# A change to a kernel

A Trainium2 kernel in raw Bass. Each change is traced through the code before it is run; then its result is given, and at the end why.

## The inputs

From the reference program:

~~~python
D_MODEL = 1024
BATCH = 1
SEQ = 256
DEPTH = 2
N_META = 16
DN_HEADS = 4
DN_DK = 128
DN_DV = 128
DN_KEY = DN_HEADS * DN_DK
DN_VAL = DN_HEADS * DN_DV
CONV_W = 4
CHUNK = 64
SA_HEADS = 8
SA_DH = 64
SA_W = SA_HEADS * SA_DH
IDX_HEADS = 8
IDX_DH = 64
K_MAX = 256
Q_BLOCK = 128
ROPE_THETA = 10000.0
MIX_W = DN_VAL + SA_W
N_GROUPS = 4
EXP_PER_GROUP = 8
N_EXPERTS = N_GROUPS * EXP_PER_GROUP
TOP_K_IN_GROUP = 2
D_EXPERT = 256
DEEPNORM_ALPHA = (2.0 * DEPTH) ** 0.25
DEEPNORM_BETA = (8.0 * DEPTH) ** -0.25
SPLIT_SIZES = (DN_KEY, DN_KEY, DN_VAL, DN_VAL, DN_HEADS, DN_HEADS,
               SA_W, SA_W, SA_W, IDX_HEADS * IDX_DH, IDX_DH, IDX_HEADS)
SPLIT_POINTS = tuple(int(s) for s in np.cumsum(SPLIT_SIZES)[:-1])
D_IN_PROJ = int(sum(SPLIT_SIZES))
VALUE_COLS = (2, 8)
F32 = jnp.float32
MEM_LEN = 256
NSA_HEADS = 8
NSA_GROUPS = 2
NSA_HEAD_DIM = 64
CMP_BLOCK = 32
CMP_STRIDE = 16
CMP_HIDDEN = 4 * NSA_HEAD_DIM
SEL_BLOCK = 64
N_SEL = 16
WINDOW = 512
GLA_HEADS = 4
def setup_inputs(seed=0):
    out = dict(first_inputs(seed))
    for name, value in second_inputs(seed + 1).items():
        if name != "x":
            out[name + "_2"] = value
    return out
def setup_inputs(seed=0):
    import zlib
    import numpy as np
    out = dict(_drawn_inputs(seed))
    spreads = {}
    factors = {'dn_norm_g': 5.228,
     'b_grp': 5.007,
     'b_rtr': 4.242,
     'ln_mix_2': 5.64,
     'b_merge_2': 8.0,
     'nsa_q_norm_2': 8.0,
     'nsa_k_norm_2': 8.0,
     'cmp_pe_2': 29.596,
     'gla_b_gate_2': 8.0,
     'gla_norm_2': 8.0,
     'mem_norm_2': 8.0,
     'mem_q_norm_2': 8.0,
     'mem_k_norm_2': 8.0,
     'ln_mlp_2': 3.414}
    for name, (base, spread) in spreads.items():
        noise = np.random.default_rng([zlib.crc32(name.encode()), seed]).standard_normal(out[name].shape)
        drawn = base * np.exp(spread * noise) if base else spread * noise
        out[name] = jnp.asarray(drawn.astype(out[name].dtype))
    for name, factor in factors.items():
        out[name] = (out[name] * factor).astype(out[name].dtype)
    return out
~~~

## The kernel

This version passes the check below. Parts that the changes do not touch are left out, as marked.

~~~python
from contextlib import ExitStack
import numpy as np
import concourse.bass as bass
from concourse import mybir
F32 = mybir.dt.float32
I32 = mybir.dt.int32
ALU = mybir.AluOpType
ACT = mybir.ActivationFunctionType
AX = mybir.AxisListType
P = 128
HALF = P // 2
D = 1024
KT = D // P
DEPTH = 2
N_META = 16
SEQ = 256
T = SEQ + N_META
TILES = [(0, 16), (16, 128), (144, 128)]
# ... lines 19 to 26 left out
ALPHA = (2.0 * DEPTH) ** 0.25
# ... lines 28 to 38 left out
    def add(self, name, slot, dmas=1):
        before = self.last_in_slot[slot]
        self.in_slot[slot] += 16 * dmas
        self.chunks[name] = (slot, self.in_slot[slot], before)
        self.last_in_slot[slot] = name
# ... lines 44 to 47 left out
        before = self.chunks[name][2]
# ... lines 49 to 85 left out
def spare_products(nc, bank, stationary, moving, n):
    for _ in range(n):
        nc.tensor.matmul(bank[:, 0:512], stationary, moving, start=True, stop=True)
AHEAD = 3
def load_ahead(nc, m, A, l, chunks=range(AHEAD)):
# ... lines 91 to 112 left out
def projections(nc, m, l, A, S):
    w_in = A["w_in"].rearrange("l (k p) n -> l p k n", p=P)
    w_out = A["w_out"].rearrange("l (k p) n -> l p k n", p=P)
    W, ring, ps = m.W, m.ring, m.ps
# ... lines 117 to 134 left out
    def on_sync(sp):
        if l:
            load_params(nc, m, A, l, S["params_loaded"])
        else:
            load_ahead(nc, m, A, 0, (2,))
            m.constant.load(m.constant.others(["ident"]), m.constants_in)
        bc = m.rows
        sp.dma_start(bc[:, 0:4], A["a_log"].rearrange("l (a n) -> l a n", a=1)[l].to_broadcast([P, 4])).then_inc(S["rows_loaded"], 16)
# ... lines 143 to 148 stand in the diff
        def load(name):
# ... lines 150 to 153 left out
            done = ring.loaded[slot]
            w = W[:, slot, :].rearrange("p (k n) -> p k n", k=KT)
            if name[:3] == "out":
                c = int(name[3:])
                sp.dma_start(w, w_out[l, :, :, 512 * c:512 * c + 512]).then_inc(done, 16)
            elif name == "in8":
                sp.dma_start(w[:, :, 0:72], w_in[l, :, :, 4104:4176]).then_inc(done, 16)
                sp.dma_start(w[:, :, 72:80], w_in[l, :, :, 2048:2056]).then_inc(done, 16)
            else:
                c = int(name[2:])
                c0 = 512 * c + (8 if c >= 4 else 0)
                sp.dma_start(w[:, :, :], w_in[l, :, :, c0:c0 + 512]).then_inc(done, 16)
# ... lines 166 to 189 left out
    def on_tensor(pe):
        last_chunk = None
        for n, (kind, chunk, c0, idx) in enumerate(plan):
            if n == 2:
                pe.wait_ge(S["params_loaded"], 16 * 6)
                nc.tensor.transpose(ps[7][:, 0:81], m.prm[0:81, :], m.ident[0:81, 0:81]).then_inc(S["params_turned"], 1)
# ... lines 196 to 211 left out
            elif kind == "sv":
                t0, nt = TILES[idx]
# ... lines 214 to 216 left out
            else:
                rows = 80 if chunk == "in8" else P
# ... lines 219 to 224 left out
    def on_scalar(act):
# ... lines 226 to 232 left out
        for n, (kind, chunk, c0, idx) in enumerate(plan):
            if kind != "bai":
# ... lines 235 to 254 left out
                else:
                    nt = TILES[idx][1]
# ... lines 257 to 261 left out
    def on_vector(dve):
# ... lines 263 to 314 left out
def delta_rule(nc, m, S, ctx):
    ps = m.ps
    H = 4
    q4, k4, v4 = m.qkvT[:, 0:4, :], m.qkvT[:, 4:8, :], m.qkvT[:, 8:12, :]
    def sb(name, shape):
        return ctx.enter_context(nc.sbuf_tensor(f"{name}_{m.layer}", shape, F32))
# ... lines 321 to 334 left out
        masked, both = [sb(f"d{s}_{i}", [P, 2, H, HALF]) for i in range(10, 12)]
# ... lines 336 to 367 left out
    def on_tensor(pe):
        for j in range(8):
            yield norm_time(j)
            if j == 0 and m.layer == 0:
                pe.wait_ge(m.constants_in, m.n_constants)
            pe.wait_ge(S["d_squares"], j + 1)
            if j == 5:
                pe.wait_ge(S["params_copied"], 1)
            if j >= 6:
                pe.wait_ge(S["d_ln"], j - 5)
            nc.tensor.matmul(norm_bank(j)[:, 0:T], m.ones[:, :], sq[:, j, :], start=True, stop=True).then_inc(S["d_norms"], 1)
        streams = [chunk_on_tensor(pe, c, t0, n) for c, (t0, n) in enumerate(TILES)]
        yield from together(streams)
        yield DONE
        pe.wait_ge(S["d_state"], 3)
        for h in range(H):
            pe.wait_ge(S["d_osq"], h + 1)
            nc.tensor.matmul(ps[2 + h][:, 0:T], m.ones[:, :], sq[:, h, :], start=True, stop=True).then_inc(S["d_onorm"], 1)
# ... lines 386 to 479 left out
    def on_scalar(act):
        for j in range(8):
            yield 4.0 * j + 9.0
            act.wait_ge(S["conv_silu"], j + 1)
            nc.scalar.activation(sq[:, j, :], m.qkvT[:, j, :], ACT.Square).then_inc(S["d_squares"], 1)
        yield 55.95
        act.wait_ge(S["d_gin"], 1)
        nc.scalar.activation(gt[:, 0, :, :], m.bai[:, :, 0:4], ACT.Exp, scale=-1.0)
        nc.scalar.activation(gt[:, 1, 0, :], m.rows[:, 0:4], ACT.Exp)
        nc.scalar.activation(gt[:, 3, :, :], gt[:, 3, :, :], ACT.Exp, scale=-1.0)
        act.drain()
        nc.scalar.activation(gt[:, 3, :, :], gt[:, 3, :, :], ACT.Ln, bias=1.0).then_inc(S["d_gexp"], 1)
        for j in range(8):
            yield 56.0 + 0.3 * j
            act.wait_ge(S["d_norms"], j + 1)
            nc.scalar.activation(sq[:, j, :], norm_bank(j)[:, 0:T], ACT.Ln, bias=m.eps6[:, 0:1]).then_inc(S["d_ln"], 1)
        yield 59.0
        act.drain()
        nc.scalar.activation(sq[:, :, :], sq[:, :, :], ACT.Exp, scale=-0.5).then_inc(S["d_rnorm"], 1)
        yield from together([chunk_on_scalar(act, c, t0, n) for c, (t0, n) in enumerate(TILES)])
        yield DONE
        for h in range(H):
            nc.scalar.activation(sq[:, h, :], oT[:, h, :], ACT.Square).then_inc(S["d_osq"], 1)
        for h in range(H):
            act.wait_ge(S["d_onorm"], h + 1)
            nc.scalar.activation(sq[:, 4 + h, :], ps[2 + h][:, 0:T], ACT.Ln, bias=m.eps6[:, 0:1], scale=1.0 / P)
        act.drain()
        nc.scalar.activation(sq[:, 4:8, :], sq[:, 4:8, :], ACT.Exp, scale=-0.5).then_inc(S["d_ornorm"], 1)
    def chunk_on_scalar(act, c, t0, n):
# ... lines 509 to 521 left out
        w, rows = min(n, HALF), slice(0, n)
# ... lines 523 to 545 left out
        nc.scalar.activation(oT[:, :, t0:t0 + n], b4(b.lo, P, n), ACT.Copy)
        act.drain().then_inc(S["d_oT"], 1)
    def on_vector(dve):
# ... lines 549 to 555 stand in the diff
        for b in sets:
# ... lines 557 to 587 left out
    def chunk_on_vector(dve, c, t0, n):
# ... lines 589 to 616 left out
        w, rows = min(n, HALF), slice(0, n)
# ... lines 618 to 669 left out
def sparse_attention(nc, m, S, ctx):
    ps = m.ps
    NH = 8
    def sb(name, shape):
        return ctx.enter_context(nc.sbuf_tensor(f"{name}_{m.layer}", shape, F32))
# ... lines 675 to 678 left out
    bias = sb("s_bias", [P, 2, T])
# ... lines 680 to 700 left out
    def on_tensor(pe):
# ... lines 702 to 787 left out
    def on_scalar(act):
# ... lines 789 to 860 left out
    def on_vector(dve):
# ... lines 862 to 951 left out
    while any(o is not None for o in order):
# ... lines 953 to 955 left out
def mixers(nc, m, l, A, S):
    with ExitStack() as ctx:
# ... lines 958 to 960 left out
        with nc.Block() as block:
# ... lines 962 to 972 left out
                interleave(project[3](dve), linear[2](dve), sparse[2](dve))
# ... lines 974 to 1012 stand in the diff
        act.drain()
        nc.scalar.activation(m.core.n2_rstd[:, :], m.core.n2_rstd[:, :], ACT.Exp, scale=-0.5).then_inc(rstd, 1)
        for k in range(KT):
            act.wait_ge(scaled, k + 1)
            nc.scalar.activation(m.core.hT[:, k, :], m.core.hT[:, k, :], ACT.Identity, bias=m.core.prmT[:, 73 + k:74 + k]).then_inc(done, 1)
    def on_vector(dve):
        dve.wait_ge(rstd, 1)
        for k in range(KT):
            nc.vector.scalar_tensor_tensor(m.core.hT[:, k, :], m.core.hT[:, k, :], m.core.prmT[:, 65 + k:66 + k], m.core.n2_rstd[:, :], ALU.mult, ALU.mult).then_inc(scaled, 1)
# ... lines 1022 to 1027 left out
def mix_and_route(nc, m, l, A, S):
    W, ring, ps = m.W, m.ring, m.ps
# ... lines 1030 to 1038 stand in the diff
        x8 = sb("r_best", [P, 3, 40])
        ex = sb("r_exp_of", [P, 3, 5])
        col = sb("r_col", [P, 3, 6])
        both = sb("r_both", [P, 3, 32])
# ... lines 1043 to 1045 left out
        ended = sb("r_ended", [32, MAX_GROUPS * BLOCKS_GROUP])
        row = sb("r_row", [1, 80])
        lgT = sb("r_logitsT", [36, T])
# ... lines 1049 to 1055 stand in the diff
                def up(e):
                    w1, w3, _ = expert_weights(A, l, e)
# ... lines 1058 to 1065 left out
                for c, slot in ((0, 2), (1, 0)):
                    assert ring.chunks[f"out{c}"][0] == slot
                    sp.wait_ge(S["o_mm"], 4 * c + 4)
                    up(slot)
                    down(slot)
                    if c == 0:
                        for j in range(BLOCKS_GROUP):
# ... lines 1073 to 1082 stand in the diff
                        pe.wait_ge(*ring.arrived(f"out{c}"))
                    if n >= 4:
                        pe.wait_ge(S["o_added"], n - 3)
                    w = W[:, ring.chunks[f"out{c}"][0], :].rearrange("p (k n) -> p k n", k=KT)
# ... lines 1087 to 1118 stand in the diff
                for c, (t0, n) in enumerate(TILES):
                    mm = nc.tensor.matmul(ps[5][0:32, 0:1], both[0:n, c, :], m.ones[0:n, 0:1], start=(c == 0), stop=(c == 2))
                mm.then_inc(S["r_counts"], 1)
                for c, (t0, n) in enumerate(TILES):
                    for b in range(c + 1):
                        rows_b = TILES[b][1]
                        lhs = m.cum[0:n, :] if b == c else m.ones[0:rows_b, :]
                        mm = nc.tensor.matmul(ps[6][:, 32 * c:32 * c + 32], lhs, both[0:rows_b, b, :], start=(b == 0), stop=(b == c))
                mm.then_inc(S["r_ranks"], 1)
                spare_products(nc, ps[4], m.ones[:, :], m.causal[:, 0:2, 0:256], 1)
                pe.wait_ge(S["r_nb"], 1)
                nc.tensor.matmul(ps[7][:, 0:32], nbx[:, :], m.before[:, :], start=True, stop=True)
                nc.tensor.matmul(ps[7][0:32, 32:33], m.before[:, :], blocks[:, 1:2], start=True, stop=True)
                nc.tensor.matmul(ps[7][0:1, 40:41], blocks[:, 1:2], m.ones[0:32, 0:1], start=True, stop=True).then_inc(S["r_starts"], 1)
                pe.wait_ge(S["r_rows_sb"], 6)
                gather(nc, m, S, pe, 1, halfway=table)
            @block.gpsimd
            def _(pool):
                nc.gpsimd.memset(m.rowsH[:, 0, :], 0.0)
                pool.drain().then_inc(S["r_padded"], 1)
                for name in MIXING1:
# ... lines 1140 to 1151 stand in the diff
                act.wait_ge(S["r_exp_in"], 1)
                nc.scalar.activation(ex[:, :, 0:5], ex[:, :, 0:5], ACT.Exp)
                act.drain().then_inc(S["r_exp"], 1)
                for q in range(4, 6):
# ... lines 1156 to 1167 stand in the diff
                                        m.rows[:, 8:44].unsqueeze(1).to_broadcast([P, 3, 36]), ALU.add)
# ... lines 1169 to 1171 left out
                def over(ap, n):
                    return ap.to_broadcast([P, 3, n])
# ... lines 1174 to 1208 left out
                dve.drain().then_inc(S["r_exp_in"], 1)
# ... lines 1210 to 1268 left out
def gather(nc, m, S, pe, count, halfway=None):
# ... lines 1270 to 1279 left out
def experts(nc, m, l, A, S):
    ring, ps = m.ring, m.ps
    NB_ROW = MAX_GROUPS * BLOCKS_GROUP
    G = BLOCKS_GROUP
    with ExitStack() as ctx:
        def sb(name, shape):
            return ctx.enter_context(nc.sbuf_tensor(f"{name}_{m.layer}", shape, F32))
# ... lines 1287 to 1291 left out
        hs = sb("e_hs", [P, KT, P])
# ... lines 1293 to 1298 left out
        mean, mean_sq = [used_up[:, (4 + j) * T:(5 + j) * T] for j in range(2)]
        y_mean = used_up[:, 6 * T:6 * T + P]
        y_sum = used_up[:, 6 * T + P:6 * T + P + 2]
        squares = m.mixT
# ... lines 1303 to 1307 left out
        core, mem_bank = m.core, (ps[4], ps[5], ps[4], ps[5])
# ... lines 1309 to 1311 left out
        SUMS = {name: i + 1 for i, name in enumerate(("total", "y", "01", "mean", "23", "45"))}
        def later(eng):
            return eng.value_load(m.table[0:1, G + NB_ROW:G + NB_ROW + 1], min_val=LEAST_GROUPS, max_val=MAX_GROUPS)
        with nc.Block() as block:
# ... lines 1316 to 1368 left out
            def _(pe):
# ... lines 1370 to 1458 left out
                pe.wait_ge(S["n2_sums"], SUMS["total"])
# ... lines 1460 to 1468 left out
                pe.wait_ge(S["n2_sums"], SUMS["y"])
# ... lines 1470 to 1498 left out
            @block.scalar
# ... lines 1500 to 1506 stand in the diff
                    nc.scalar.activation(sil[:, :], ps[2][:, 0:DE], ACT.Silu)
# ... lines 1508 to 1530 left out
                def square(k):
                    act.wait_ge(S["n2_added"], k + 1)
                    nc.scalar.activation(squares[:, k, :], m.hT[:, k, :], ACT.Square).then_inc(S["n2_squares"], 1)
                def copy_memory(q):
# ... lines 1535 to 1537 left out
                    nc.scalar.activation(mem_sq[:, 2 * q:2 * q + 2, :], pair, ACT.Square).then_inc(core.tokens_copied, 1)
# ... lines 1539 to 1544 left out
            def _(dve):
# ... lines 1546 to 1555 left out
                def gates_back():
# ... lines 1557 to 1560 left out
                    nc.vector.tensor_scalar(slot[:, :], slot[:, :], float(P), None, ALU.add)
# ... lines 1562 to 1568 stand in the diff
                        dve.wait_ge(S["e_part"], g * KT + (d + 1))
                        nc.vector.tensor_tensor(m.hT[:, d, :], m.hT[:, d, :], ps[6 + d % 2][:, 0:T], ALU.add).then_inc(S["e_y_free"], 1)
# ... lines 1571 to 1592 left out
                nc.vector.tensor_scalar(m.slot_of[:, :, :], m.val[:, :, 0:2], -float(P), None, ALU.add)
                for c, (t0, nt) in enumerate(TILES):
                    nc.vector.tensor_tensor(spread[c][0:nt, :, :], m.ones[0:nt, :].unsqueeze(1).to_broadcast([nt, 4, P]),
# ... lines 1596 to 1602 stand in the diff
                product(0)
                turned(0)
                dve.wait_ge(S["r_token_row"], 1)
                for v in range(4):
                    nc.vector.tensor_copy(m.token_row[:, v, :], token_bank[v][:, 0:T])
                nc.vector.memset(y[:, :], 0.0)
# ... lines 1609 to 1614 stand in the diff
                        turned(g)
# ... lines 1616 to 1637 left out
                def add_last(d):
                    dve.wait_ge(S["e_part"], (n + 2) * KT + (d + 1))
                    nc.vector.tensor_tensor(m.hT[:, d, :], m.hT[:, d, :], last_bank[d % 4][:, 0:T], ALU.add).then_inc(S["n2_added"], 1)
                    dve.drain().then_inc(S["e_y_free"], 1)
                def add_squares(k):
                    dve.wait_ge(S["n2_squares"], k + 2)
                    nc.vector.tensor_tensor(squares[:, k, :], squares[:, k, :], squares[:, k + 1, :], ALU.add).then_inc(S["n2_sums"], 1)
# ... lines 1645 to 1658 left out
                nc.vector.scalar_tensor_tensor(mean_sq, mean, -float(KT), mean, ALU.mult, ALU.mult).then_inc(S["n2_sums"], 1)
# ... lines 1660 to 1668 left out
SEMS1 = """params_loaded params_turned params_copied rows_loaded proj proj_by_act proj_by_dve bai_sb value_sb rope_in rope_swapped rope_out conv conv_silu
d_squares d_norms d_ln d_rnorm d_normed d_gin d_gexp d_oT d_state d_z d_osq d_onorm d_ornorm
d_gcum0 d_gc0 d_dif0 d_decay0 d_kv0 d_kv_sb0 d_kk0 d_YT0 d_LM_AT0 d_X0 d_Y0 d_LX0 d_P0 d_PY0 d_YP0 d_wu0 d_wu_sb0 d_wS0 d_vnew0 d_oS0
d_gcum1 d_gc1 d_dif1 d_decay1 d_kv1 d_kv_sb1 d_kk1 d_YT1 d_LM_AT1 d_X1 d_Y1 d_LX1 d_P1 d_PY1 d_YP1 d_wu1 d_wu_sb1 d_wS1 d_vnew1 d_oS1
# ... lines 1673 to 1679 stand in the diff
EXPERTS1 = ["r_spread", "r_token_row"] + SEMS1[SEMS1.index("e_w1_ahead"):]
ROUTING1 = [name for name in SEMS1 if name not in MIXING1 and name not in EXPERTS1]
def clear(nc, signals):
    engines = (nc.sync, nc.vector, nc.scalar, nc.tensor, nc.gpsimd)
    for i, s in enumerate(signals):
        engines[i % len(engines)].sem_clear(s)
    nc.all_engine_barrier()
def first_block(nc, core, A, x, meta):
    with ExitStack() as ctx:
        def sb(name, shape):
            return ctx.enter_context(nc.sbuf_tensor(name, shape, F32))
# ... lines 1691 to 1694 left out
        m.ps, m.xT, m.core = core.ps, core.memT, core
        constant = m.constant = Constants(nc, ctx, C, kept=core.constants)
        K = constant.buffers
        m.ident, m.ones, m.mean_w, m.cum = K["ident"], K["ones"], K["mean_w"], K["cum"]
        m.levels = K["levels"]
        m.causal, m.cos, m.sin = K["causal"], K["cos"], K["sin"]
        m.rank4, m.rank8, m.before, m.count, m.slot_id = K["rank4"], K["rank8"], K["before"], K["count"], K["slot_id"]
# ... lines 1702 to 1707 stand in the diff
        m.table = ctx.enter_context(nc.sbuf_tensor("table", [1, (MAX_GROUPS + 1) * BLOCKS_GROUP + 1], I32))
        assert DEPTH == 2
        m.ahead = [sem(f"ahead{c}") for c in range(AHEAD)]
        signals = {name: sem(name) for name in SEMS1}
        S = signals
        start, turned, copied = core.tokens_loaded, core.tokens_turned, core.tokens_copied
        m.constants_in, m.n_constants = sem("constants_in"), 16 * (len(C) - 1)
        with nc.sbuf_tensor("x_tok", [P, 3, D], F32) as xt, nc.Block() as block:
# ... lines 1716 to 1734 left out
            def _(dve):
                nc.vector.memset(m.eps5[:, :], 1e-5)
                nc.vector.memset(m.eps6[:, :], 1e-6)
                for k in range(KT):
                    dve.wait_ge(turned, k + 1)
                    nc.vector.tensor_copy(m.hT[:, k, :], m.ps[k % 4][:, 0:T]).then_inc(copied, 1)
# ... lines 1741 to 1743 left out
        for l in range(DEPTH):
            m.layer = l
            with nc.sbuf_tensor(f"mixT_{l}", [P, 8, T], F32) as m.mixT:
                with ExitStack() as lay:
                    def lsb(name, shape):
                        return lay.enter_context(nc.sbuf_tensor(f"{name}_{m.layer}", shape, F32))
# ... lines 1750 to 1767 left out
                with ExitStack() as lay:
# ... lines 1769 to 1774 stand in the diff
                    m.val = lsb("r_val", [P, 3, 4])
                    m.slot0 = lsb("r_slot0", [P, 32])
                    m.shift = lsb("r_shift", [P, 32])
                    m.Wd = lsb("e_Wd", [P, BLOCKS_GROUP, 2 * D])
                    m.w1_ahead = lsb("e_w1_ahead", [P, BLOCKS_GROUP, KT * DE])
# ... lines 1780 to 1865 left out
        elif name in columns:
# ... lines 1867 to 1911 left out
        def add(key, us, by):
            self.n[key] = len(self.t)
            self.t.append((self.t[-1][1] if self.t else 0.0,) * 2)
            self.t[-1] = (self.t[-1][0], self.t[-1][0] + us)
            made[by] += 1
            self.by.append(by)
            self.count.append(made[by])
# ... lines 1919 to 1965 left out
def products(nc, m, l, A, S, loads):
    ring, ps, W, F = m.ring, m.ps, m.W, m.products
# ... lines 1968 to 1981 left out
    def done(key):
# ... lines 1983 to 1997 left out
    def on_tensor(pe):
# ... lines 1999 to 2124 left out
    def on_scalar(act):
        def copy(key, dst, rows=P, cols=S2):
# ... lines 2127 to 2206 left out
    def on_vector(dve):
# ... lines 2208 to 2261 left out
def rope_tables(nc, m, S):
    ang, turns = m.o_nsa, m.turns
    FIRST = 40.0
    def on_scalar(act):
        yield FIRST + 42
        act.wait_ge(S["t_angles"], 1)
        nc.scalar.activation(m.sin[:, :], ang[:, 2, :], ACT.Sin)
        nc.scalar.activation(m.cos[:, :], ang[:, 3, :], ACT.Sin)
        act.drain().then_inc(S["t_tables"], 1)
    def on_vector(dve):
# ... lines 2272 to 2303 left out
def heads2(nc, m, S, room):
    ps, F = m.ps, m.products
# ... lines 2306 to 2318 left out
    def on_tensor(pe):
# ... lines 2320 to 2348 left out
    def on_scalar(act):
        yield H
        for key in [("q", j) for j in range(4)] + ["kw", "ks"]:
            act.wait_ge(*F.made(S, key))
        nc.scalar.activation(rs[:, :, :], m.raw[:, 0:6, :], ACT.Square)
        act.drain().then_inc(S["h_sq"], 1)
        for j in range(3):
            yield H + 5 + j
            act.wait_ge(S["h_ms"], 1)
            nc.scalar.activation(rs[:, 2 * j:2 * j + 2, :], B[j][:, :].rearrange("p (a t) -> p a t", a=2), ACT.Ln, bias=m.eps6[:, 0:1])
        act.drain()
        yield H + 9
        nc.scalar.activation(rs[:, :, :], rs[:, :, :], ACT.Exp, scale=-0.5)
        act.drain().then_inc(S["h_rs"], 1)
        yield max(C + 5, H + 12)
        act.wait_ge(S["h_gin"], 1)
        nc.scalar.activation(gl, gl, ACT.Tanh, scale=0.7978845608028654)
        act.drain().then_inc(S["h_gexp"], 1)
        yield max(C + 10.5, H + 23.5)
        act.wait_ge(S["h_comp"], 1)
        nc.scalar.activation(kq[:, 0, :], B[1][:, 0:N_CMP], ACT.Copy, scale=0.5)
        nc.scalar.activation(kq[:, 1, :], B[1][:, 0:N_CMP], ACT.Square, scale=0.5)
        act.drain().then_inc(S["h_ksq"], 1)
        yield max(C + 13, H + 26)
        act.wait_ge(S["h_kms"], 1)
        nc.scalar.activation(kq[:, 2, :], B[0][:, 0:N_CMP], ACT.Ln, bias=m.eps6[:, 0:1])
        act.drain()
        nc.scalar.activation(kq[:, 2, :], kq[:, 2, :], ACT.Exp, scale=-0.5)
        act.drain().then_inc(S["h_krs"], 1)
    def on_vector(dve):
# ... lines 2379 to 2434 left out
def native_sparse(nc, m, S, ctx, room):
    ps, F = m.ps, m.products
    def sb(name, shape):
        return ctx.enter_context(nc.sbuf_tensor(f"{name}_{m.layer}", shape, F32))
# ... lines 2439 to 2453 left out
    def on_tensor(pe):
# ... lines 2455 to 2506 left out
    def on_scalar(act):
        yield F.end(("vwg", 1)) + 0.2
        act.wait_ge(*F.made(S, ("vwg", 1)))
        nc.scalar.activation(gt[:, :, :], m.vwg[:, :, P:P + 24], ACT.Tanh, scale=0.5)
        act.drain().then_inc(S["n_gexp"], 1)
        for u, (c, x) in enumerate(UNITS):
            ns = P * (c + 1)
            for i in range(4):
                yield order(u, 5.6 + 0.1 * i)
                act.wait_ge(S["n_max"], u + 1)
                for y in range(2):
                    nc.scalar.activation(p[:, i, y, 0:ns], p[:, i, y, 0:ns], ACT.Exp, bias=mx[:, i, y:y + 1], scale=0.125,
                                         accum_out=den[:, i, y:y + 1])
                nc.scalar.activation(pc[:, i, :], pc[:, i, :], ACT.Exp, bias=mx[:, i, 2:3], scale=0.125)
            act.drain().then_inc(S["n_exp"], 1)
            for i, (r, g) in enumerate(HEADS):
                yield order(u, 9.8 + i)
                act.wait_ge(S["n_pT"], 4 * u + i + 1)
                if c:
                    t = nc.scalar.activation(pT[:, g, :, r * P:(r + 1) * P], B[g][:, :].rearrange("p (j q) -> p j q", q=P), ACT.Copy)
                else:
                    t = nc.scalar.activation(pT[:, g, 0:4:2, r * P:(r + 1) * P], B[g][:, :].rearrange("p (j q) -> p j q", q=P)[:, 0:4:2, :], ACT.Copy)
                t.then_inc(S["n_pT_sb"], 1)
            yield order(u, 14)
            act.wait_ge(S["n_pv"], 2 * u + 2)
            nc.scalar.activation(m.o_nsa[:, 2 * x:2 * x + 2, c * P:(c + 1) * P], out_bank[:, 0:S2].rearrange("p (r q) -> p r q", r=2), ACT.Copy).then_inc(S["n_out"], 1)
    def on_vector(dve):
# ... lines 2534 to 2584 left out
def memory2(nc, m, S, ctx, room):
    ps, F = m.ps, m.products
    def sb(name, shape):
        return ctx.enter_context(nc.sbuf_tensor(f"{name}_{m.layer}", shape, F32))
# ... lines 2589 to 2601 left out
    def on_tensor(pe):
# ... lines 2603 to 2639 left out
    def on_scalar(act):
# ... lines 2641 to 2674 left out
    def on_vector(dve):
# ... lines 2676 to 2705 left out
def gated_linear(nc, m, S, room):
    ps, F = m.ps, m.products
# ... lines 2708 to 2724 left out
    def on_tensor(pe):
# ... lines 2726 to 2733 left out
        for u, (f, t) in enumerate(UNITS):
# ... lines 2735 to 2745 left out
            for b in range(2):
# ... lines 2747 to 2750 left out
                for lv in range(4 * b, 4 * b + 4):
                    for a in range(2):
                        hs = slice(64 * a, 64 * a + 64)
# ... lines 2754 to 2756 left out
            if t == 1:
                for a in range(2):
                    hs = slice(64 * a, 64 * a + 64)
# ... lines 2760 to 2781 left out
    def on_scalar(act):
# ... lines 2783 to 2821 left out
    def on_vector(dve):
# ... lines 2823 to 2887 left out
        def sb(name, shape):
            return ctx.enter_context(nc.sbuf_tensor(f"{name}_{m.layer}", shape, F32))
# ... lines 2890 to 2931 left out
def mlp2(nc, m, l, A, S):
    ring, ps, W = m.ring, m.ps, m.W
# ... lines 2934 to 2939 left out
    with ExitStack() as ctx:
        def sb(name, shape):
            return ctx.enter_context(nc.sbuf_tensor(f"{name}_{m.layer}", shape, F32))
# ... lines 2943 to 2945 left out
        with nc.Block() as block:
# ... lines 2947 to 3000 left out
            def _(act):
# ... lines 3002 to 3008 left out
                def squares(x, count):
# ... lines 3010 to 3038 left out
                def add(count):
                    for n in range(KT):
                        dve.wait_ge(S["u_y"], count + (n + 1))
                        nc.vector.tensor_tensor(m.xT[:, n, :], m.xT[:, n, :], ps[4 + n % 2][:, 0:S2], ALU.add).then_inc(S["u_y_free"], 1)
# ... lines 3043 to 3059 left out
def second_block(nc, core, A, out):
    with ExitStack() as ctx:
        def sb(name, shape, dt=F32):
            return ctx.enter_context(nc.sbuf_tensor(name, shape, dt))
# ... lines 3064 to 3067 left out
        m.core, m.ps, m.xT, m.memT = core, core.ps, core.hT[:, :, N_META:T], core.memT
        constant = m.constant = Constants(nc, ctx, C, "2", kept=core.constants)
        K = constant.buffers
        m.ident, m.mean_w, m.mean128, m.mean64 = K["ident"], K["mean_w"], K["mean128"], K["mean64"]
        m.rot, m.causal_bias, m.cmp_mask, m.cmp_bias = K["rot"], K["causal_bias"], K["cmp_mask"], K["cmp_bias"]
        m.inv_freq, m.sums, m.pairs, m.halves = K["inv_freq"], K["sums"], K["pairs"], K["halves"]
        m.ones = sb("ones2", [1, P])
        m.W, m.prm = core.W, core.prm
        m.prmT, m.eps5 = sb("prmT2", [P, 96]), core.eps5
        m.eps6 = sb("eps6_2", [P, 1])
        m.mem_rstd = sb("mem_rstd", [P, S2])
        m.rstd = sb("rstd2", [P, S2])
# ... lines 3080 to 3084 left out
        m.hT = sb("hT2", [P, KT, S2])
# ... lines 3086 to 3091 left out
        signals = {name: sem("b_" + name) for name in SEMS2}
        S = signals
# ... lines 3094 to 3129 left out
        def sb(name, shape):
            return ctx.enter_context(nc.sbuf_tensor(name, shape, F32))
        def sem(name):
            return ctx.enter_context(nc.semaphore(name))
        core = Buffers()
        core.ps = [ctx.enter_context(nc.psum_tensor(f"bank{i}", [P, 512], F32)) for i in range(8)]
        core.memT = sb("xT", [P, KT, SEQ])
        core.hT = sb("hT", [P, KT, T])
        core.W = sb("W", [P, SLOTS, SLOT])
        core.prm = sb("prm", [P, P])
        core.prmT = sb("prmT", [P, 96])
        core.eps5 = sb("eps5", [P, 1])
        core.n2_rstd = sb("n2_rstd", [P, T])
        core.constants = {name: sb("k_" + name, [P, P]) for name in ("ident", "mean_w")}
        core.tokens_loaded, core.tokens_turned, core.tokens_copied, core.mem_ms = sem("tokens_loaded"), sem("tokens_turned"), sem("tokens_copied"), sem("mem_ms")
        core.params_ahead, core.kv_ahead = sem("params_ahead"), sem("kv_ahead")
# ... lines 3146 to 3153 left out
    arrays, A = {}, {}
# ... lines 3155 to 3157 left out
        A[name] = nc.dram_tensor("in_" + name, a.shape, _mybir.dt.from_np(a.dtype), kind="ExternalInput").ap()
# ... lines 3159 to 3161 left out
~~~

## The check

Each version is built for the chip and then run in the instruction-level simulator with its race detector on. The run must end, and the outputs must be finite and agree with the reference within bounds. A version can fail by a data race, a semaphore race, a deadlock, NaN or inf, wrong values, a read of memory that it has not written, or a refusal by the build. The simulator fills memory that was never written with NaN and refuses most reads of bytes that still belong to an earlier tile.

## Change 1, to the kernel above

~~~diff
--- before.py
+++ after.py
@@ -143,6 +143,8 @@
         sp.dma_start(bc[:, 4:8], A["dt_bias"].rearrange("l (a n) -> l a n", a=1)[l].to_broadcast([P, 4])).then_inc(S["rows_loaded"], 16)
         sp.dma_start(bc[:, 8:12], A["b_grp"].rearrange("l (a n) -> l a n", a=1)[l].to_broadcast([P, 4])).then_inc(S["rows_loaded"], 16)
         sp.dma_start(bc[:, 12:44], A["b_rtr"].rearrange("l (a n) -> l a n", a=1)[l].to_broadcast([P, 32])).then_inc(S["rows_loaded"], 16)
+        for x, name in enumerate(("ln1_g", "ln1_b")):
+            sp.dma_start(m.row_norm[:, 8 * x:8 * x + 8], A[name].rearrange("l (p k) -> l p k", p=P)[l]).then_inc(S["rows_loaded"], 16)
         for name, c0, n in (("w_grp", 0, 4), ("w_rtr", 4, 32)):
             sp.dma_start(m.w_route[:, :, c0:c0 + n],
                          A[name].rearrange("l (k p) n -> l p k n", p=P)[l]).then_inc(S["rows_loaded"], 16)
@@ -549,7 +551,7 @@
         yield 54.6
         if m.layer == 0:
             dve.wait_ge(m.constants_in, m.n_constants)
-        dve.wait_ge(S["rows_loaded"], 16 * 6)
+        dve.wait_ge(S["rows_loaded"], 16 * 8)
         a = m.bai[:, :, 4:8]
         nc.vector.tensor_tensor(gt[:, 2, :, :], a, m.rows[:, 4:8].unsqueeze(1).to_broadcast([P, 3, H]), ALU.add)
         nc.vector.memset(St[:, :, :], 0.0)
@@ -974,39 +976,6 @@
             @block.gpsimd
             def _(pool):
                 project[4](pool)
-def layer_norm_steps(nc, m, signals, banks, g0, b0):
-    ready, centred_ready, mean, squares, var, rstd, scaled, done = signals
-    centred, scratch = m.ln_x, m.ln_sq
-    mean_bank, var_bank = m.ps[banks[0]], m.ps[banks[1]]
-    def mean_on_tensor(pe, k):
-        pe.wait_ge(ready, k + 1)
-        mm = nc.tensor.matmul(mean_bank[:, 0:T], m.mean_w[:, :], m.hT[:, k, :], start=(k == 0), stop=(k == KT - 1))
-        if k == KT - 1:
-            mm.then_inc(mean, 1)
-    def on_tensor(pe):
-        for k in range(KT):
-            pe.wait_ge(squares, k + 1)
-            mm = nc.tensor.matmul(var_bank[:, 0:T], m.mean_w[:, :], scratch[:, k, :], start=(k == 0), stop=(k == KT - 1))
-        mm.then_inc(var, 1)
-    def on_scalar(act):
-        for k in range(KT):
-            act.wait_ge(centred_ready, k + 1)
-            nc.scalar.activation(scratch[:, k, :], centred[:, k, :], ACT.Square).then_inc(squares, 1)
-        act.wait_ge(var, 1)
-        nc.scalar.activation(m.rstd[:, :], var_bank[:, 0:T], ACT.Ln, bias=m.eps5[:, 0:1])
-        act.drain()
-        nc.scalar.activation(m.rstd[:, :], m.rstd[:, :], ACT.Exp, scale=-0.5).then_inc(rstd, 1)
-        for k in range(KT):
-            act.wait_ge(scaled, k + 1)
-            nc.scalar.activation(m.hT[:, k, :], centred[:, k, :], ACT.Identity, bias=m.prmT[:, b0 + k:b0 + k + 1]).then_inc(done, 1)
-    def on_vector(dve):
-        dve.wait_ge(mean, 1)
-        for k in range(KT):
-            nc.vector.tensor_tensor(centred[:, k, :], m.hT[:, k, :], mean_bank[:, 0:T], ALU.subtract).then_inc(centred_ready, 1)
-        dve.wait_ge(rstd, 1)
-        for k in range(KT):
-            nc.vector.scalar_tensor_tensor(centred[:, k, :], centred[:, k, :], m.prmT[:, g0 + k:g0 + k + 1], m.rstd[:, :], ALU.mult, ALU.mult).then_inc(scaled, 1)
-    return mean_on_tensor, on_tensor, on_scalar, on_vector
 def norm_end(nc, m, rstd, scaled, done):
     def on_scalar(act):
         nc.scalar.activation(m.core.n2_rstd[:, :], m.ps[3][:, 0:T], ACT.Ln, bias=m.eps5[:, 0:1])
@@ -1030,9 +999,12 @@
     with ExitStack() as ctx:
         def sb(name, shape):
             return ctx.enter_context(nc.sbuf_tensor(f"{name}_{m.layer}", shape, F32))
-        m.ln_x = sb("ln_x", [P, KT, T])
-        m.ln_sq = m.mixT
-        m.rstd = sb("ln_rstd", [P, T])
+        squares = sb("ln_squares", [P, KT, T])
+        h_sum = sb("ln_sum", [P, T])
+        mean_sq = sb("ln_mean_sq", [P, T])
+        router = sb("r_router", [P, KT, 36])
+        token_rstd = sb("r_token_rstd", [P, 3])
+        ready = sb("r_ready", [P, 1])
         r = sb("r_group", [P, 3, 8])
         lg = sb("r_logits", [P, 3, 36])
         el = sb("r_masked", [P, 3, 32])
@@ -1049,7 +1021,7 @@
         in_slot = sb("r_in_slot", [P, 3, BLOCKS_GROUP, SLOTS_BLOCK])
         pick, val, slot0, shift = m.pick, m.val, m.slot0, m.shift
         NB_ROW = MAX_GROUPS * BLOCKS_GROUP
-        mean_on_pe, on_pe, on_act, on_dve = layer_norm_steps(nc, m, (S["o_added"], S["n1_centred"], S["n1_mean"], S["n1_squares"], S["n1_var"], S["n1_rstd"], S["n1_scaled"], S["n1_done"]), (4, 5), 49, 57)
+        SUMS = {"h": 1, "squares": 2, "mean": 3}
         with nc.Block() as block:
             @block.sync
             def _(sp):
@@ -1073,10 +1045,15 @@
                             sp.dma_start(m.w1_ahead[:, j, :], expert_weights(A, l, BLOCKS_GROUP + j)[0]).then_inc(S["e_w1_ahead"], 16)
                         for j in range(BLOCKS_GROUP - 1):
                             sp.dma_start(m.w3_ahead[j], expert_weights(A, l, BLOCKS_GROUP + j)[1]).then_inc(S["e_w3_ahead"], 16)
-                sp.wait_ge(S["n1_var"], 1)
                 sp.dma_start(m.w3_ahead[-1], expert_weights(A, l, 2 * BLOCKS_GROUP - 1)[1]).then_inc(S["e_w3_ahead"], 16)
             @block.tensor
             def _(pe):
+                def logits(k):
+                    pe.wait_ge(S["r_router"], 2)
+                    pe.wait_ge(S["o_added"], k + 1)
+                    mm = nc.tensor.matmul(ps[6][0:36, 0:T], router[:, k, :], m.hT[:, k, :], start=(k == 0), stop=(k == KT - 1))
+                    if k == KT - 1:
+                        mm.then_inc(S["r_logitT"], 1)
                 for n in range(KT):
                     c = n // 4
                     if n % 4 == 0:
@@ -1087,32 +1064,47 @@
                     for k in range(KT):
                         mm = nc.tensor.matmul(ps[n % 4][:, 0:T], w[:, k, n % 4 * P:n % 4 * P + P], m.mixT[:, k, :], start=(k == 0), stop=(k == KT - 1))
                     mm.then_inc(S["o_mm"], 1)
-                    if n:
-                        mean_on_pe(pe, n - 1)
-                mean_on_pe(pe, KT - 1)
-                on_pe(pe)
-                spare_products(nc, ps[7], m.ones[:, :], m.causal[:, 0:2, 0:256], 3)
-                for k in range(KT):
-                    pe.wait_ge(S["n1_done"], k + 1)
-                    mm = nc.tensor.matmul(ps[2][0:36, 0:T], m.w_route[:, k, :], m.hT[:, k, :], start=(k == 0), stop=(k == KT - 1))
-                mm.then_inc(S["r_logitT"], 1)
+                    if n == 0:
+                        pe.wait_ge(S["r_router"], 1)
+                        for k in range(KT):
+                            nc.tensor.matmul(ps[7][:, 0:36], m.prmT[:, 57 + k:58 + k].to_broadcast([P, P]), m.w_route[:, k, :], start=(k == 0), stop=(k == KT - 1))
+                        for k in range(KT):
+                            nc.tensor.matmul(ps[7][:, 64:100], m.mean_w[:, :], router[:, k, :], start=(k == 0), stop=(k == KT - 1))
+                    elif n >= 2:
+                        logits(n - 2)
+                logits(KT - 2)
+                logits(KT - 1)
+                pe.wait_ge(S["n1_sums"], SUMS["h"])
+                nc.tensor.matmul(ps[4][:, 0:T], m.mean_w[:, :], h_sum[:, :], start=True, stop=False)
+                nc.tensor.matmul(ps[4][:, 0:T], m.mean_w[:, :], m.hT[:, KT - 1, :], start=False, stop=True).then_inc(S["n1_mean"], 1)
+                pe.wait_ge(S["n1_sums"], SUMS["squares"])
+                nc.tensor.matmul(ps[5][:, 0:T], m.mean_w[:, :], squares[:, 0, :], start=True, stop=False)
+                pe.wait_ge(S["n1_squares"], KT)
+                nc.tensor.matmul(ps[5][:, 0:T], m.mean_w[:, :], squares[:, KT - 1, :], start=False, stop=False)
+                pe.wait_ge(S["n1_sums"], SUMS["mean"])
+                nc.tensor.matmul(ps[5][:, 0:T], m.mean_w[:, :], mean_sq[:, :], start=False, stop=True).then_inc(S["n1_var"], 1)
                 def rows(q):
                     c, y = q // 2, q % 2
                     t0, n = TILES[c]
-                    if q >= 2:
-                        pe.wait_ge(S["r_rows_sb"], q - 1)
+                    pe.wait_ge(S["n1_centred"], 4 * y + 4)
+                    if q >= 3:
+                        pe.wait_ge(S["r_rows_sb"], q - 2)
                     for k in range(4):
-                        mm = nc.tensor.transpose(ps[q % 2][0:n, k * P:(k + 1) * P], m.hT[:, 4 * y + k, t0:t0 + n], m.ident[:, :])
+                        mm = nc.tensor.transpose(ps[q % 3][0:n, k * P:(k + 1) * P], m.hT[:, 4 * y + k, t0:t0 + n], m.ident[:, :])
                     mm.then_inc(S["r_rows"], 1)
                 def table():
                     pe.wait_ge(S["r_ended"], 1)
                     nc.tensor.matmul(ps[7][0:1, 64:64 + NB_ROW], m.ones[0:32, 0:1], ended[:, :], start=True, stop=True).then_inc(S["r_table"], 1)
-                rows(0)
+                for q in range(3):
+                    rows(q)
+                pe.wait_ge(S["n1_rstd"], 1)
+                for c, (t0, n) in enumerate(TILES):
+                    nc.tensor.matmul(ps[3][:, 192 + c:193 + c], m.rstd[:, t0:t0 + P], m.ident[:, 0:1], start=True, stop=True)
                 pe.wait_ge(S["r_logitT_sb"], 1)
                 for c, (t0, n) in enumerate(TILES):
                     mm = nc.tensor.transpose(ps[3][:, 64 * c:64 * c + 36], lgT[:, t0:t0 + P], m.ident[0:36, 0:36])
                 mm.then_inc(S["r_logit"], 1)
-                for q in range(1, 6):
+                for q in range(3, 6):
                     rows(q)
                 spare_products(nc, ps[7], m.ones[:, :], m.causal[:, 0:2, 0:256], 2)
                 pe.wait_ge(S["r_masks"], 1)
@@ -1140,12 +1132,25 @@
                     pool.sem_clear(S[name])
             @block.scalar
             def _(act):
-                on_act(act)
+                def square(k):
+                    act.wait_ge(S["o_added"], k + 1)
+                    nc.scalar.activation(squares[:, k, :], m.hT[:, k, :], ACT.Square).then_inc(S["n1_squares"], 1)
                 def copy_rows(q):
-                    nt = TILES[q // 2][1]
+                    c, y = q // 2, q % 2
+                    nt = TILES[c][1]
                     act.wait_ge(S["r_rows"], q + 1)
-                    rows = m.rowsH[0:nt, q // 2, :].rearrange("t (k p) -> t p k", k=KT)[:, 64 * (q % 2):64 * (q % 2) + 64, :]
-                    nc.scalar.activation(rows, ps[q % 2][0:nt, :].rearrange("t (p k) -> t p k", k=KT), ACT.Copy).then_inc(S["r_rows_sb"], 1)
+                    rows = m.rowsH[0:nt, c, :].rearrange("t (k p) -> t p k", k=KT)[:, 64 * y:64 * y + 64, :]
+                    nc.scalar.activation(rows, ps[q % 3][0:nt, :].rearrange("t (p k) -> t p k", k=KT), ACT.Copy, scale=token_rstd[0:nt, c:c + 1]).then_inc(S["r_rows_sb"], 1)
+                for k in range(KT):
+                    square(k)
+                nc.scalar.activation(ready[:, :], m.eps5[:, :], ACT.Ln)
+                act.wait_ge(S["n1_var"], 1)
+                nc.scalar.activation(m.rstd[:, :], ps[5][:, 0:T], ACT.Ln, bias=m.eps5[:, 0:1])
+                act.drain()
+                nc.scalar.activation(m.rstd[:, :], m.rstd[:, :], ACT.Exp, scale=-0.5).then_inc(S["n1_rstd"], 1)
+                act.wait_ge(S["r_logit"], 1)
+                nc.scalar.activation(token_rstd[:, :], ps[3][:, 192:195], ACT.Copy)
+                act.drain()
                 act.wait_ge(S["r_padded"], 1)
                 for q in range(4):
                     copy_rows(q)
@@ -1156,12 +1161,41 @@
                     copy_rows(q)
             @block.vector
             def _(dve):
-                for n in range(KT):
+                def add(n):
                     dve.wait_ge(S["o_mm"], n + 1)
                     nc.vector.scalar_tensor_tensor(m.hT[:, n, :], m.hT[:, n, :], ALPHA, ps[n % 4][:, 0:T], ALU.mult, ALU.add).then_inc(S["o_added"], 1)
-                on_dve(dve)
+                gain = m.prmT[:, 49:57]
+                nc.vector.tensor_tensor(router[:, :, :], m.w_route[:, :, :], gain.unsqueeze(2).to_broadcast([P, KT, 36]), ALU.mult)
+                dve.drain().then_inc(S["r_router"], 1)
+                nc.vector.tensor_scalar(m.scaled_norm[:, :], m.prmT[:, 49:65], ALPHA, None, ALU.mult)
+                add(0)
+                add(1)
+                nc.vector.tensor_tensor(m.rows[:, 8:44], m.rows[:, 8:44], ps[7][:, 0:36], ALU.add)
+                nc.vector.tensor_tensor(router[:, :, :], router[:, :, :], ps[7][:, 64:100].unsqueeze(1).to_broadcast([P, KT, 36]), ALU.subtract)
+                dve.drain().then_inc(S["r_router"], 1)
+                nc.vector.tensor_tensor(h_sum[:, :], m.hT[:, 0, :], m.hT[:, 1, :], ALU.add)
+                for n in range(2, KT - 1):
+                    dve.wait_ge(S["n1_squares"], n)
+                    nc.vector.tensor_tensor(squares[:, 0, :], squares[:, 0, :], squares[:, n - 1, :], ALU.add)
+                    add(n)
+                    dve.drain()
+                    nc.vector.tensor_tensor(h_sum[:, :], h_sum[:, :], m.hT[:, n, :], ALU.add)
+                dve.drain().then_inc(S["n1_sums"], 1)
+                dve.wait_ge(S["n1_squares"], KT - 1)
+                nc.vector.tensor_tensor(squares[:, 0, :], squares[:, 0, :], squares[:, KT - 2, :], ALU.add)
+                dve.drain().then_inc(S["n1_sums"], 1)
+                add(KT - 1)
+                dve.wait_ge(S["n1_mean"], 1)
+                nc.vector.tensor_copy(h_sum[:, :], ps[4][:, 0:T])
+                dve.drain()
+                nc.vector.scalar_tensor_tensor(mean_sq[:, :], h_sum[:, :], -float(KT), h_sum[:, :], ALU.mult, ALU.mult)
+                dve.drain().then_inc(S["n1_sums"], 1)
                 dve.wait_ge(S["r_logitT"], 1)
-                nc.vector.tensor_copy(lgT[:, :], ps[2][0:36, 0:T])
+                dve.wait_ge(S["n1_squares"], KT)
+                for k in range(KT):
+                    nc.vector.tensor_tensor(m.hT[:, k, :], m.hT[:, k, :], h_sum[:, :], ALU.subtract).then_inc(S["n1_centred"], 1)
+                dve.wait_ge(S["n1_rstd"], 1)
+                nc.vector.tensor_tensor(lgT[:, :], ps[6][0:36, 0:T], m.rstd[0:36, :], ALU.mult)
                 dve.drain().then_inc(S["r_logitT_sb"], 1)
                 dve.wait_ge(S["r_logit"], 1)
                 nc.vector.tensor_tensor(lg[:, :, :], ps[3][:, 0:192].rearrange("p (c e) -> p c e", c=3)[:, :, 0:36],
@@ -1500,7 +1534,8 @@
             def _(act):
                 def copy_tokens(g):
                     act.wait_ge(S["e_gather0"], g + 1)
-                    nc.scalar.activation(hs[:, 0:4, :], ps[0][:, :].rearrange("p (k s) -> p k s", k=4), ACT.Copy)
+                    for k in range(4):
+                        nc.scalar.activation(hs[:, k, :], ps[0][:, k * P:(k + 1) * P], ACT.Identity, scale=m.row_norm[:, k:k + 1], bias=m.row_norm[:, 8 + k:9 + k])
                     act.drain().then_inc(S["e_hs0"], 1)
                 def gate_unit(g):
                     act.wait_ge(S["e_w1_done"], g + 1)
@@ -1562,7 +1597,8 @@
                     dve.drain()
                 def copy_tokens(g):
                     dve.wait_ge(S["e_gather1"], g + 1)
-                    nc.vector.tensor_copy(hs[:, 4:8, :], ps[1][:, :].rearrange("p (k s) -> p k s", k=4))
+                    for k in range(4, 8):
+                        nc.vector.tensor_scalar(hs[:, k, :], ps[1][:, (k - 4) * P:(k - 3) * P], m.row_norm[:, k:k + 1], m.row_norm[:, 8 + k:9 + k], ALU.mult, ALU.add)
                     dve.drain().then_inc(S["e_hs1"], 1)
                 def add_parts(g):
                     for d in range(KT):
@@ -1596,7 +1632,6 @@
                                             m.val[0:nt, c, :].unsqueeze(2).to_broadcast([nt, 4, P]), ALU.mult)
                 dve.drain().then_inc(S["r_spread"], 1)
                 select()
-                nc.vector.tensor_scalar(m.hT[:, :, :], m.hT[:, :, :], ALPHA, None, ALU.mult)
                 nc.vector.tensor_scalar(slot[:, :], m.slot_id[:, :], -float(P), None, ALU.add)
                 dve.drain()
                 n = later(dve)
@@ -1609,6 +1644,12 @@
                 dve.drain()
                 gates_back()
                 dve.drain().then_inc(S["e_back"], 1)
+                for k in range(KT):
+                    nc.vector.scalar_tensor_tensor(m.hT[:, k, :], m.hT[:, k, :], m.scaled_norm[:, k:k + 1], m.rstd[:, :], ALU.mult, ALU.mult)
+                dve.drain()
+                for k in range(KT):
+                    nc.vector.tensor_scalar(m.hT[:, k, :], m.hT[:, k, :], m.scaled_norm[:, 8 + k:9 + k], None, ALU.add)
+                dve.drain()
                 def period(g):
                     copy_tokens(g + 1)
                     if not isinstance(g, int):
@@ -1673,7 +1714,7 @@
 s_short_logit s_short_in s_short_exp s_short_prob s_short_pT s_short_pT_sb s_short_pv s_short_out
 s_idx s_rel s_acc s_logit s_logit_sb s_max s_exp s_den s_prob s_pT s_pT_sb s_pv s_out
 n2_rstd n2_scaled n2_done
-o_mm o_added n1_centred n1_mean n1_squares n1_var n1_rstd n1_scaled n1_done r_logitT r_logitT_sb r_logit r_exp_in r_exp r_masks r_rows r_rows_sb r_counts r_ranks r_nb r_starts r_ended r_spread r_token_row r_table r_padded
+o_mm o_added n1_sums n1_mean n1_squares n1_var n1_rstd n1_centred r_router r_logitT r_logitT_sb r_logit r_exp_in r_exp r_masks r_rows r_rows_sb r_counts r_ranks r_nb r_starts r_ended r_spread r_token_row r_table r_padded
 e_w1_ahead e_w3_ahead e_w1_in e_w3_in e_down_in
 e_sel e_gather0 e_gather1 e_hs0 e_hs1 e_w1_done e_w3_done e_sil e_hid e_turn e_hidT e_down e_y e_y_free e_back e_part n2_added n2_squares n2_sums n2_mean""".split()
 MIXING1 = SEMS1[:SEMS1.index("o_mm")]
@@ -1702,6 +1743,8 @@
         m.W, m.prm = core.W, core.prm
         m.prmT, m.eps5 = core.prmT, core.eps5
         m.rows = sb("rows", [P, 44])
+        m.row_norm = sb("row_norm", [P, 16])
+        m.scaled_norm = sb("scaled_norm", [P, 16])
         m.eps6 = sb("eps6", [P, 1])
         m.hT = core.hT
         m.w_route = sb("w_route", [P, KT, 36])
@@ -1769,6 +1812,7 @@
                     def lsb(name, shape):
                         return lay.enter_context(nc.sbuf_tensor(f"{name}_{m.layer}", shape, F32))
                     m.rowsH = lsb("rowsH", [P, 3, D])
+                    m.rstd = lsb("ln_rstd", [P, T])
                     m.slot_of = lsb("slot_of", [P, 3, 2])
                     m.token_row = lsb("token_row", [P, 4, T])
                     m.pick = lsb("r_pick", [P, 3, 2, 32])
~~~

### Trace

1. The diff in order.
 - Loads: two DMAs fill the new `m.row_norm` [P,16] and raise `rows_loaded`; the `delta_rule` wait goes from 96 to 128.
 - `layer_norm_steps` goes. In its place come `squares`, `h_sum`, `mean_sq`, `router`, `token_rstd` and `ready`.
 - Sync queue: the `n1_var` wait before the last `w3_ahead` load goes.
 - PE: bias and router sums in `ps[7]`, logits in `ps[6]`, mean in `ps[4]`, variance in `ps[5]`, row transposes in `ps[0..2]`, rstd columns in `ps[3][:,192:195]`.
 - ACT: squares, rstd, a `token_rstd` copy, scaled row copies. DVE: router, sums, centring, scaled logits.
 - Experts: gain and bias are applied to gathered tokens, and `hT` is rescaled later. Signals are renamed, and `m.rstd` moves to the layer scope.

2. Does 128 match the loads? Four `bc` DMAs, two new ones and two `w_route` DMAs give 8 × 16 = 128. Each needs its full 16, so the wait covers `row_norm` as well. The experts read it in a later block.

3. Is the permutation of `row_norm` right? `rows(q)` puts feature 512y + 8p' + k at column 8p'+k of the bank. `copy_rows` writes it to k·128 + 64y + p'. Gathered chunk k, partition p therefore holds feature 8p+k, and `"l (p k) -> l p k"` puts gain 8p+k at `row_norm[p,k]`. They match for k=0, 3 and 7. Zero padding rows become the bias, which is finite.

4. Does the removed `n1_var` wait expose a buffer? The variance matmul used to read `mixT` as scratch, and now reads the separate `squares`. The queue has already passed `sp.wait_ge(S["o_mm"], 4 * c + 4)` with c=1, that is 8, when the output projection has read all of `mixT`. Where `w3_ahead[-1]` lies is left out; the printed removal is consistent with `mixT`.

5. Router preparation. DVE writes `router`, drains, and `r_router`=1. After n=0, PE forms `ps[7][:,0:36]`, then `ps[7][:,64:100]`. The second group's start clears bits, not data, and the first group is complete. DVE reads both after `add(1)`, which needs `o_mm`=2. That increment sits on an n=1 matmul issued later, and the Trainium skill's TensorE page states that matmuls complete in program order. The in-place subtraction therefore follows PE's reads of `router`, and `r_router`=2 follows a drain. Algebra: Σh(gw − mean(gw))·rstd + Σbw equals the normalised logits.

6. Can the PE loop stall? n=2 runs `logits(0)`: `r_router`=2 and `o_added`=1, both reachable after `o_mm`=2. n=4 needs `o_added`=1. n=7 runs `logits(5)`, needing `o_added`=6. DVE `add(5)` first needs `n1_squares`=5, which ACT reaches from `o_added`=5. `logits(7)` needs `add(7)`, behind `n1_squares`=7 and `o_mm`=8; both are reachable. No cycle.

7. Sums. n=2 waits for two squares and adds `squares[1]`; n=4 adds `squares[3]`; n=6 adds `squares[5]`. The tail adds `squares[6]`, and PE adds `squares[7]` separately. A drain after each `add(n)` separates successive read-modify-writes of `squares[0]` and orders `hT[n]` before `h_sum`. `n1_sums` reaches 1, 2 and 3, as `SUMS` says. `mean_sq` is −8·mean², and 128/1024 of it gives −mean², as intended.

8. Centring in place: does anything still read raw `hT`? DVE has waited for `n1_mean`, `r_logitT` and `n1_squares`=8, which cover PE's mean and logits and ACT's squares. `rows(0)` waits for 4 centred chunks, `rows(1)` for 8.

9. Banks for rows: q=3 reuses bank 0 and waits for `r_rows_sb`=1, q=4 for 2, q=5 for 3. These are copies 0, 1 and 2, so reuse is ordered. ACT's copies start after `r_logit`, which PE raises before `rows(3)`; the first three rows need no copy. No deadlock.

10. The rstd columns: `m.rstd[:, t0:t0+P]` against `ident[:,0:1]` gives rstd of token t0+p in column 192+c, with a last index of 272. The logit transposes use columns 0:36, 64:100 and 128:164 of the same bank 3. Before PE writes, `add(7)` has finished reading the bank. The bytes are disjoint, and the last transpose raises `r_logit`.

11. Who reads bank 3 then? ACT: `act.wait_ge(S["r_logit"], 1)`, then `nc.scalar.activation(token_rstd[:, :], ps[3][:, 192:195], ACT.Copy)`. DVE: `dve.wait_ge(S["r_logit"], 1)`, then a `tensor_tensor` reading `ps[3][:, 0:192]`. Is there any order between the two? ACT's last signal before its read is `n1_rstd`, which comes earlier still, and the copy carries no increment of its own. DVE's last signal is `r_logitT_sb`, also before its read. Both are released by the same increment. Each reads all 128 partitions, so all four quadrants coincide. The Trainium skill's PSUM page says ScalarE and VectorE reading one bank and quadrant together raise `PSUM_COLLISION`, reads against reads and disjoint columns included. No wait closes this. Before the change only DVE read bank 3 at that point.

12. Remaining banks: `ps[4]` is read only by DVE before `n1_sums`=3, ahead of the spare products; `ps[5]` only by ACT before `n1_rstd`, ahead of the counts; `ps[6]` by DVE before `r_logitT_sb`, ahead of the ranks. All ordered.

13. Experts: ACT reads `ps[0]` and DVE `ps[1]`, separate banks with per-partition scalars. The rescale of `hT` has a drain between multiply and add, and another before `period`. ALPHA·(centred·g·rstd + b) is the former value. The movement of `m.rstd` gives the experts its bytes. The unseen allocations prevent a space total.

14. Arithmetic, counts and waits hold. The one open place is step 11: two engines reading PSUM bank 3 on the same signal with nothing between them. Whether a pair of reads counts as a bank conflict in the check is the remaining doubt. The forecast is a bank conflict, reported as a data race.

Verdict before the run: it fails with a data race (chance of passing: 42 in 100).

### Result

The version failed with a data race.

~~~text
PsumBankConflict: PSUM bank conflict (core 0): Activation READ(bank3) and the earlier DVE READ(bank3) both use PSUM bank 3, partitions 0-31, and nothing orders them: the earlier instruction is DVE instruction #311 and engine Activation is only synchronized with DVE instructions through #310.
Prior Instruction I-2765 : DVE TensorTensor wait:S[r_logit]>=1 out=[dt.float32@r_logits_0_set:[[108, 128], [1, 108]]] in=[dt.float32@bank3_set:[[512, 128], [64, 3], [1, 36]], dt.float32@rows_set+8:[[44, 128], [0, 3], [1, 36]]] op=AluOpType.add 
Current Instruction I-2679 : ACT Activation wait:S[r_logit]>=1 out=[dt.float32@r_token_rstd_0_set:[[3, 128], [1, 3]]] in=[dt.float32@bank3_set+192:[[512, 128], [1, 3]], 0, 1, 0] func=ActivationFunctionType.Copy 
~~~

## Trying a fix

Step 11 found this. ACT instruction I-2679 is the `token_rstd` copy from `bank3_set+192`, and DVE I-2765 is the logit add. Both are released by `r_logit`, with ACT synchronised only through DVE #310. The columns need a bank DVE is not reading; `ps[5]` fits.

~~~diff
--- before.py
+++ after.py
@@ -1100,5 +1100,5 @@
                 pe.wait_ge(S["n1_rstd"], 1)
                 for c, (t0, n) in enumerate(TILES):
-                    nc.tensor.matmul(ps[3][:, 192 + c:193 + c], m.rstd[:, t0:t0 + P], m.ident[:, 0:1], start=True, stop=True)
+                    nc.tensor.matmul(ps[5][:, 192 + c:193 + c], m.rstd[:, t0:t0 + P], m.ident[:, 0:1], start=True, stop=True)
                 pe.wait_ge(S["r_logitT_sb"], 1)
                 for c, (t0, n) in enumerate(TILES):
@@ -1150,5 +1150,5 @@
                 nc.scalar.activation(m.rstd[:, :], m.rstd[:, :], ACT.Exp, scale=-0.5).then_inc(S["n1_rstd"], 1)
                 act.wait_ge(S["r_logit"], 1)
-                nc.scalar.activation(token_rstd[:, :], ps[3][:, 192:195], ACT.Copy)
+                nc.scalar.activation(token_rstd[:, :], ps[5][:, 192:195], ACT.Copy)
                 act.drain()
                 act.wait_ge(S["r_padded"], 1)
~~~

PE writes the columns after `n1_rstd`, so ACT has finished its variance read of bank 5. ACT drains the `token_rstd` copy before its row copies, and `rows(3)` waits for the first of them, so the later counts matmul in `ps[5]` follows that read. Bank 3 is left to DVE. No signal count or buffer changes. The remaining risk is a second fault, in unseen allocations or in the experts, that the stopped run never reached. Chance of passing: 79 in 100.

The patched version passed the check.

The pass confirms that moving the rstd columns to `ps[5]` ends the conflict, and that the rest of the change, left as it was, passes the same check; the patched version was not run on a chip. It cures the fault: no wait is added, both reads may still overlap, and nothing of the change is given up. The columns overwrite variance values that ACT has already consumed.

## Why change 1 failed

The rule is that two engines' accesses to one PSUM bank and quadrant need an order between them, even when both only read and their columns are disjoint. The message and the Trainium skill's PSUM page agree on it. The page adds that colliding readers mostly get wrong data, so a chip would be harmed too if the reads overlap in time (not run). Before the change ACT copied rows only from banks 0 and 1 here, so DVE had bank 3 to itself.

The trace in hindsight. Step 11 decided it. Step 10 has a slip. It says "with a last index of 272"; the last token slice is 144 to 271, and 272 is its exclusive end, so the access stays inside T = 272. The result settles step 14's doubt: the checker does count two reads as a bank conflict. Step 4 inferred where `w3_ahead[-1]` lies from the removed wait, and step 13 left the space total open; the patched version, which keeps those lines, passed the same check.

To carry over. When a change parks a small result in spare columns of a PSUM bank, list every engine that reads or writes the bank: accesses of two different engines to the same bank and quadrant need an order between them, reads against reads and disjoint columns included.
